# A change to a kernel

A Trainium2 kernel in raw Bass. Each change is traced through the code before it is run; then its result is given, and at the end why.

## The inputs

From the reference program:

~~~python
D_MODEL = 1024
BATCH = 1
SEQ = 256
DEPTH = 2
GRID_W = 64
CTX_LEN = 256
N_MIXERS = 2
N_A_LAYERS = (DEPTH + 1) // 2
N_B_LAYERS = DEPTH // 2
D_FF = 2816
N_MOD = 9
EPS = 1e-6
ROPE_BASE = 10000.0
Q_BLOCK = 128
NEG_INF = -1e30
A_HEADS = 8
A_HEAD_DIM = 64
A_V_DIM = 2 * A_HEAD_DIM
A_QKV_COLS = 3 * A_HEADS * A_V_DIM
A_WIDTH = A_HEADS * A_V_DIM
B_Q_HEADS = 16
B_KV_HEADS = 4
B_HEAD_DIM = 64
B_GROUP = B_Q_HEADS // B_KV_HEADS
B_QKV_COLS = (B_Q_HEADS + 2 * B_KV_HEADS) * B_HEAD_DIM
B_WIDTH = B_Q_HEADS * B_HEAD_DIM
WINDOW = 128
BAND_BLOCK = 128
HEAD_DIM = 64
NORM_EPS = 1e-6
RWKV_HEADS = 8
RWKV_WIDTH = RWKV_HEADS * HEAD_DIM
RWKV_DECAY_RANK = 64
RWKV_ICLR_RANK = 64
RWKV_GATE_RANK = 128
RWKV_GN_EPS = 64e-5
NSA_Q_HEADS = 8
NSA_KV_GROUPS = 2
NSA_CMP_LEN = 32
NSA_CMP_STRIDE = 16
NSA_CMP_HIDDEN = 256
NSA_SEL_BLOCK = 64
NSA_SEL_TOPN = 16
NSA_WINDOW = 512
NSA_FORCE_SCORE = 1e9
SWA_Q_HEADS = 8
SWA_KV_HEADS = 2
SWA_WINDOW = 128
REL_BUCKETS = 32
PEER_HEADS = 8
def setup_inputs(seed=0):
    out = dict(first_inputs(seed))
    for name, value in second_inputs(seed + 1).items():
        if name != "x":
            out[name + "_2"] = value
    return out
def setup_inputs(seed=0):
    import zlib
    import numpy as np
    out = dict(_drawn_inputs(seed))
    spreads = {}
    factors = {'b_q_gain': 6.371,
     'b_k_gain': 6.087,
     'b_sink': 8.0,
     'ln2_w_2': 3.203,
     'lnf_w_2': 2.844,
     'rwkv_k_k_2': 4.841,
     'rwkv_ln_w_2': 4.67,
     'rwkv_ln_b_2': 4.17,
     'nsa_pe_k_2': 7.796,
     'swa_sinks_2': 7.122}
    for name, (base, spread) in spreads.items():
        noise = np.random.default_rng([zlib.crc32(name.encode()), seed]).standard_normal(out[name].shape)
        drawn = base * np.exp(spread * noise) if base else spread * noise
        out[name] = __import__('jax').numpy.asarray(drawn.astype(out[name].dtype))
    for name, factor in factors.items():
        out[name] = (out[name] * factor).astype(out[name].dtype)
    return out
~~~

## The kernel

This version passes the check below. Parts that the changes do not touch are left out, as marked.

~~~python
import math
from contextlib import ExitStack
import numpy as np
import concourse.bass as bass
from concourse import mybir
P = 128
F32 = mybir.dt.float32
F32R = mybir.dt.float32r
U32 = mybir.dt.uint32
I32 = mybir.dt.int32
ALU = mybir.AluOpType
ACT = mybir.ActivationFunctionType
AX = mybir.AxisListType.X
D = 1024
DC = D // P
LAT, CTX = 256, 256
TOK = LAT + CTX
FF = 2816
FC = FF // P
NMOD = 9
# ... lines 21 to 30 left out
CH = 64
GN_EPS = 64e-5
DECAY = -math.exp(-0.5)
N_CMP, CMP_LEN, CMP_STRIDE = 15, 32, 16
PEER_H, PEER_K, NKEYS = 8, 16, 128
# ... lines 36 to 38 left out
W_TILE = 16
W_SLOTS = 3
GROUP = W_TILE // 2
SPLITS = 4
HALF = FC // 2
HALF_GROUPS = HALF * (2 * DC + DC) // GROUP
GATED_GROUPS = 2 * HALF * DC // GROUP
ABREAST = 4
assert GROUP == DC
IN = dict(rw=0, nq=1792, nkc=2304, nvc=2432, nks=2560, nvs=2688, nkw=2816, nvw=2944, ngate=3072,
# ... lines 49 to 54 stand in the diff
        if len(plan) % W_TILE + width > W_TILE:
            while len(plan) % W_TILE:
                plan.append(None)
        plan.append((name, layer, row, col, width))
        plan.extend(["+"] * (width - 1))
    def align():
        while len(plan) % W_TILE:
            plan.append(None)
    def ffn(which, layer):
# ... lines 64 to 73 stand in the diff
                        add(f"ffn_{which}_wi", layer, k * P, half * FF + j * P)
            for m in range(DC):
                for f in range(part, part + HALF):
                    add(f"ffn_{which}_wo", layer, f * P, m * P)
    def square(name, layer, cols, rows=D, abreast=1):
# ... lines 79 to 87 left out
    for half in range(2):
# ... lines 89 to 134 left out
    while len(plan) % W_TILE:
        plan.append(None)
# ... lines 137 to 146 stand in the diff
W_TILES = len(PLAN) // W_TILE
def columns(widths):
    at, out = 0, {}
# ... lines 150 to 153 left out
VEC_AT, N_VEC = columns([
    ("ada_b", 2 * NMOD * DC), ("a_q_gain", 1), ("a_k_gain", 1), ("a_subln", 1), ("b_q_gain", 1),
    ("b_k_gain", 1), ("ln1", 2 * DC), ("ln2", 2 * DC), ("lnf", DC), ("mu", 2 * 14), ("w0", 2 * RC), ("a0", 2 * RC),
    ("k_k", 2 * RC), ("k_a", 2 * RC), ("r_k", 2 * RC), ("ln_w", 2 * RC), ("ln_b", 2 * RC), ("pe_k", 2 * 16),
# ... lines 158 to 166 stand in the diff
    n = np.maximum(dist, 0)
    nf = np.maximum(n, 16).astype(np.float32)
    large = 16 + (np.log(nf / 16) / math.log(128 / 16) * 16).astype(np.int32)
    return np.where(n < 16, n, np.minimum(large, 31))
def constants():
    c = np.zeros((P, N_CONST), np.float32)
    def put(name, a):
        at, w = CONST_AT[name]
        c[:, at:at + w] = np.asarray(a, np.float32).reshape(P, w)
# ... lines 176 to 181 stand in the diff
    for m in range(P):
        if m % 32 < 16:
            rot[m + 16, m] = -1
# ... lines 185 to 207 left out
    put("iota", np.tile(np.arange(PEER_K), (P, 1)))
    fold = np.zeros((4, 2, N_CMP + 1, 2, N_CMP), np.float32)
# ... lines 210 to 212 left out
    put("carry", np.tile(np.arange(LAT) % CH != 0, (P, 1)))
    put("eps", np.full((P, 1), EPS))
    put("gn_eps", np.full((P, 1), GN_EPS))
    oh = np.zeros((33, 2, OH), np.float32)
    dist = 255 - np.arange(OH)
    for n, last in enumerate((256, 128)):
        oh[t5_bucket(dist), n, np.arange(OH)] = 1
        oh[32, n] = np.where((dist >= 0) & (dist < last), 0, NEG)
# ... lines 221 to 223 left out
    def __init__(self, sem, unit=1):
        self.sem, self.unit, self.seen = sem, unit, {}
    def due(self, eng, n=1):
        self.seen[id(eng)] = self.seen.get(id(eng), 0) + n
        return self.unit * self.seen[id(eng)]
class Ring:
    def __init__(self, full, free, bufs):
        self.full, self.free, self.bufs = full, free, bufs
        self.claimed, self.taken = 0, 0
    def given_back(self, n=1):
        return max(self.claimed + n - len(self.bufs), 0)
    def filled(self, n=1):
        return self.taken + n
    def coming(self):
        return self.bufs[self.claimed % len(self.bufs)]
    def claim(self):
        self.claimed += 1
        return self.bufs[(self.claimed - 1) % len(self.bufs)]
# ... lines 242 to 248 stand in the diff
            return ctx.enter_context(nc.semaphore(name))
        def sb(name, shape, dt=F32):
            return ctx.enter_context(nc.sbuf_tensor(name, shape, dt))
        def signal(name, unit=1):
            return Signal(sem(name), unit)
        def ring(name, bufs):
            return Ring(sem(name + "_full"), sem(name + "_free"), bufs)
        xT = sb("xT", [P, DC, TOK])
        hT = sb("hT", [P, DC, TOK])
        wt = sb("wt", [P, W_SLOTS, W_TILE * P])
        ada_t = sb("ada_t", [P, 2, D])
        cst = sb("cst", [P, N_CONST])
        vec = sb("vec", [P, N_VEC])
        mod = sb("mod", [P, 2, NMOD * DC, 2])
        silu_cc = sb("silu_cc", [P, 2, D])
        rstd = sb("rstd", [P, TOK])
        small = sb("small", [P, 64])
        mini = sb("mini", [P, 784])
        with ExitStack() as split:
            def part(name, *shape):
                return split.enter_context(nc.sbuf_tensor(name, [P, *shape], F32R))
# ... lines 270 to 280 left out
        ps = ctx.enter_context(nc.psum_tensor("ps", [P, 8, 512], F32))
        def const(name, i=0, w=None):
            at, width = CONST_AT[name]
            w = w or width
            return cst[:, at + i * w:at + (i + 1) * w]
        def v(name, i=0, w=1):
            at = VEC_AT[name][0] + i
# ... lines 288 to 294 stand in the diff
            def __call__(self, *shape):
                n = int(np.prod(shape))
                a = arena[:, self.at:self.at + n]
                self.at += n
# ... lines 299 to 302 left out
                return a.rearrange(f"p ({' '.join(names)}) -> p {' '.join(names)}",
# ... lines 304 to 310 stand in the diff
        cond_loaded = sem("cond_loaded")
        silu_done = sem("silu_done")
        mod_set = sem("mod_set")
        sq_ready = signal("sq_ready")
# ... lines 315 to 318 left out
        sum_ready = signal("sum_ready")
# ... lines 320 to 322 left out
        D_ = ring("psd", [ps[:, i, :] for i in range(4)])
        A_ = ring("psa", [ps[:, 4 + i, :] for i in range(4)])
# ... lines 325 to 340 left out
        class Weights:
            def __init__(self, pe):
                self.pe, self.at, self.owed, self.tile = pe, 0, 0, None
            def next(self, *key, width=1):
                while PLAN[self.at] in (None, "+"):
                    self.at += 1
                assert PLAN[self.at] == (*key, width), (PLAN[self.at], key, width)
                tile, b = divmod(self.at, W_TILE)
                if self.tile != tile:
                    self.pe.wait_ge(w_full[tile % W_SLOTS], 16 * (tile // W_SLOTS + 1))
                    if self.tile is not None:
                        self.owed += 1
                    self.tile = tile
                self.at += 1
                return wt[:, tile % W_SLOTS, b * P:(b + width) * P]
# ... lines 356 to 358 left out
            def wait_for(self, *key):
                tile = PLAN.index((*key, 1)) // W_TILE
                self.pe.wait_ge(w_full[tile % W_SLOTS], 16 * (tile // W_SLOTS + 1))
# ... lines 362 to 372 left out
        def make_mm(pe, W):
            def mm(o, lhsT, rhs, start=True, stop=True, inc=None, **kw):
                ins = pe.matmul(o, lhsT, rhs, start=start, stop=stop, **kw)
                if inc is not None:
                    ins.then_inc(inc, 1)
                elif W.owed and not start:
                    ins.then_inc(w_free, 1)
                    W.owed -= 1
                return ins
            return mm
        def pe_project(pe, W, mm, name, l, cols, T, ring_of, src, parts_ready=False):
# ... lines 384 to 392 left out
        def pe_norm(pe, mm, T):
            pe.wait_ge(A_.free, A_.given_back())
            bank = A_.claim()
            for k in range(DC):
                pe.wait_ge(sq_ready.sem, sq_ready.due(pe))
                mm(bank[:, 0:T], ones, hT[:, k, 0:T], k == 0, k == DC - 1, A_.full if k == DC - 1 else None)
        def act_part(act, k, T, sq=hT):
            act.wait_ge(res_ready.sem, res_ready.due(act))
            act.activation(sq[:, k, 0:T], xT[:, k, 0:T], ACT.Square).then_inc(part_ready.sem, 1)
        def dve_part(dve, step, k, T, sq=hT, total=None):
# ... lines 403 to 407 left out
            if k == DC - 2:
                part_ready.due(dve)
                dve.sem_inc(sum_ready.sem, 1)
# ... lines 411 to 415 left out
        def pe_parts(pe, mm, T, idle=0):
            pe.wait_ge(A_.free, A_.given_back())
            bank = A_.claim()
            pe.wait_ge(sum_ready.sem, sum_ready.due(pe))
# ... lines 420 to 435 left out
            step(act.activation(out_, out_, ACT.Exp, scale=-0.5))
# ... lines 437 to 443 stand in the diff
            for k in range(DC):
                dve.scalar_tensor_tensor(out=hT[:, k, 0:T], in0=xT[:, k, 0:T], scalar=v(gain, first + k),
                                         in1=rstd[:, 0:T], op0=ALU.mult, op1=ALU.mult).then_inc(h_ready.sem, 1)
        def modulate(act, l, which, T, k):
# ... lines 448 to 452 left out
        def dve_residual(dve, step, m, l, which, T, last, nxt=None):
# ... lines 454 to 469 left out
            else:
# ... lines 471 to 479 stand in the diff
        split_ring = ring("split", [(w_hi[:, i], w_lo[:, i]) for i in range(SPLITS)])
        w_hi_ready = signal("w_hi_ready")
        h_hi_ready = signal("h_hi_ready")
        raw_ready = signal("raw_ready")
        def groups_of(name, layer, cols, col=0):
            first = PLAN.index((name, layer, 0, col, 1))
            assert first % W_TILE == 0
            return range(first // GROUP, first // GROUP + cols // P * DC // GROUP)
        def raw_group(g):
            return wt[:, (g // 2) % W_SLOTS, (g % 2) * GROUP * P:(g % 2 + 1) * GROUP * P]
        class SplitHi:
            def __init__(self, act, groups, begun=0, ahead=SPLITS):
                self.act, self.left = act, list(groups)[begun:]
                for _ in range(ahead - begun):
                    self.ahead()
            def ahead(self):
                if self.left:
                    g = self.left.pop(0)
                    self.act.wait_ge(w_full[(g // 2) % W_SLOTS], 16 * (g // 2 // W_SLOTS + 1))
                    self.act.wait_ge(split_ring.free, split_ring.given_back())
                    hi, _ = split_ring.claim()
                    self.act.activation(hi, raw_group(g), ACT.Copy).then_inc(w_hi_ready.sem, 1)
        split_done = [0]
        class SplitLo:
            def __init__(self, dve, step, groups, begun=0, ahead=SPLITS, kept=None):
                self.dve, self.step, self.left, self.kept = dve, step, list(groups)[begun:], kept
                for _ in range(ahead - begun):
                    self.ahead()
            def ahead(self):
                if self.left:
                    g = self.left.pop(0)
                    self.dve.wait_ge(w_hi_ready.sem, w_hi_ready.due(self.dve))
                    hi, lo = split_ring.bufs[split_done[0] % SPLITS]
                    split_done[0] += 1
                    self.step(self.dve.tensor_tensor(lo, raw_group(g), hi.bitcast(F32), ALU.subtract))
                    self.dve.sem_inc(split_ring.full, 1)
                    if g % 2 and g != self.kept:
                        self.dve.sem_inc(w_free, 1)
        BEGUN = 2
        def with_next(groups, following):
            return [*groups, *(following[:BEGUN] if following else ())]
        class SplitWeights:
            def __init__(self, pe, W):
                self.pe, self.W, self.group, self.owed = pe, W, None, 0
            def next(self, *key, width=1):
                W = self.W
                while PLAN[W.at] in (None, "+"):
                    W.at += 1
                assert PLAN[W.at] == (*key, width), (PLAN[W.at], key)
                group, b = divmod(W.at, GROUP)
                if self.group != group:
                    self.pe.wait_ge(split_ring.full, split_ring.filled())
                    self.bufs = split_ring.take()
                    if self.group is not None:
                        self.owed += 1
                    self.group = group
                W.at += 1
                return [w[:, b * P:(b + width) * P] for w in self.bufs]
            def mm(self, o, pairs, start, stop, inc):
                for i, (a, b) in enumerate(pairs):
                    ins = self.pe.matmul(o, a, b, start=start and i == 0, stop=stop and i == len(pairs) - 1)
                if inc is not None:
                    ins.then_inc(inc, 1)
                elif self.owed and not start:
                    ins.then_inc(split_ring.free, 1)
                    self.owed -= 1
# ... lines 546 to 548 left out
        def keep_on(pe, bank, n):
            for _ in range(n):
                pe.matmul(bank, ones, cst[:, 0:512], start=True, stop=True)
        def three(a, b):
# ... lines 553 to 559 stand in the diff
                return hi
            for k in range(DC - 1):
# ... lines 562 to 570 stand in the diff
            for i in range(0, len(columns), 2):
                ws = [high(k, c, bank) for c, _, bank in columns[i:i + 2]]
                if i == 0:
                    pe.wait_ge(h_ready.sem, h_ready.due(pe))
                for hi, (_, r, bank) in zip(ws, columns[i:i + 2]):
                    SW.mm(bank[:, 0:T], ((hi, h_lo[:, k, 0:T]),), False, True, r.full)
        def pe_split_project(pe, SW, name, cols, T, r, abreast=0, before=lambda k: None):
            if abreast:
                pe.wait_ge(r.free, r.given_back(abreast))
                pe_by_chunk(pe, SW, [(c, r, r.claim()) for c in cols[:abreast]], T, lambda k, c: (name, 0, k * P, c),
                            before)
            for c in cols[abreast:]:
                pe.wait_ge(r.free, r.given_back())
                bank = r.claim()
                for k in range(DC):
                    SW.mm(bank[:, 0:T], three(SW.next(name, 0, k * P, c), h_parts(k, 0, T)), k == 0, k == DC - 1,
                          r.full if k == DC - 1 else None)
        def pool_ada(pool, blocks):
# ... lines 589 to 624 stand in the diff
                    if m // DC in (1, 4, 7):
                        step(dve.tensor_scalar(a, a, 1.0, None, ALU.add))
                    elif m // DC in (2, 8):
                        step(dve.tensor_scalar(a, a, 0.5, None, ALU.mult))
        def dve_low(dve, k, T):
            dve.wait_ge(h_hi_ready.sem, h_hi_ready.due(dve))
            dve.tensor_tensor(h_lo[:, k, 0:T], hT[:, k, 0:T], h_hi[:, k, 0:T].bitcast(F32),
# ... lines 632 to 663 stand in the diff
            for k in range(DC):
                act.wait_ge(xn_ready.sem, xn_ready.due(act))
                for r in range(T // LAT):
                    seg = slice(r * LAT, (r + 1) * LAT)
# ... lines 668 to 673 left out
        def dve_split_norm(dve, step, groups, l, sub, T, abreast=False):
            weights = SplitLo(dve, step, groups, BEGUN, BEGUN)
            dve.wait_ge(rstd_ready.sem, rstd_ready.due(dve))
            for k in range(DC + 2):
                if k < DC:
                    if k == DC - 1:
                        dve_scaled(dve, step, k, T, l, sub)
                    dve.tensor_tensor(hT[:, k, 0:T], hT[:, k, 0:T], rstd[:, 0:T], ALU.mult).then_inc(xn_ready.sem, 1)
# ... lines 682 to 693 left out
        hid_hi_ready = signal("hid_hi_ready")
        silu_ring = ring("silu", [hT[:, i, :] for i in range(3)])
# ... lines 696 to 710 stand in the diff
                        pe.wait_ge(r.free, r.given_back())
                        bank = r.claim()
# ... lines 713 to 716 left out
                for m in range(DC):
                    pe.wait_ge(D_.free, D_.given_back())
                    bank = D_.claim()
                    for f in range(HALF):
                        if m == 0:
                            pe.wait_ge(hid_ready.sem, hid_ready.due(pe))
                        w = SW.next(f"ffn_{which}_wo", l, (part + f) * P, m * P)
# ... lines 724 to 738 stand in the diff
                act.wait_ge(silu_ring.free, silu_ring.given_back())
                bank, s = A_.take(), silu_ring.claim()
                step(act.activation(s[:, 0:T], bank[:, 0:T], ACT.Silu))
                act.sem_inc(A_.free, 1)
                act.sem_inc(silu_ring.full, 1)
            def hidden(j):
                act.wait_ge(raw_ready.sem, raw_ready.due(act))
                act.activation(hid_hi[:, j, 0:T], hid_raw[:, 0:T], ACT.Copy).then_inc(hid_hi_ready.sem, 1)
# ... lines 747 to 765 left out
        def dve_ffn(dve, step, which, l, sub, T, following, ada=(), nxt=None, first=False):
            ada = 2 * ABREAST * [[]] + spread(ada, 2 * HALF_GROUPS - 2 * ABREAST - 4) + 4 * [[]]
            groups = with_next(ffn_groups(which, l), following)
# ... lines 769 to 809 left out
        def pe_heads(pe, SW, mm, name, cols):
            n = len(cols)
            for i in range(n + 2):
# ... lines 813 to 816 left out
                if 1 <= i <= n:
# ... lines 818 to 820 left out
                    mm(A_.claim(), bones, sq).then_inc(A_.full, 1)
                if i >= 2:
# ... lines 823 to 825 left out
                    mm(D_.claim()[:, 0:LAT], const("rot"), qn).then_inc(D_.full, 1)
        def act_heads(act, step, n, weights):
            for i in range(n + 1):
                if i < n:
# ... lines 830 to 834 left out
                    act.activation(raw, bank, ACT.Copy).then_inc(raw_ring.full, 1)
# ... lines 836 to 865 left out
                    step(dve.tensor_tensor(outs[i][:, 0:LAT], qn, const("cos"), ALU.mult))
# ... lines 867 to 871 left out
                    step(dve.tensor_tensor(tmp_a[:, 0:LAT], bank[:, 0:LAT], const("sin"), ALU.mult))
# ... lines 873 to 887 left out
        def act_a_qkv(act, step):
            weights = act_split_norm(act, A_QKV, 0, 1, TOK)
            act_heads(act, step, 16, weights)
# ... lines 891 to 896 stand in the diff
                      [a_gain] * 8 + [v("a_k_gain")] * 8, weights)
            for half in range(2):
                for _ in range(DC // 2):
                    weights.ahead()
                for t in range(4):
                    dve.wait_ge(D_.full, D_.filled())
                    bank = D_.take()
                    dve.tensor_copy(vA[:, t, half * 512:(half + 1) * 512], bank).then_inc(D_.free, 1)
# ... lines 905 to 933 left out
        SA, SB, SN = Attention("a"), Attention("b"), Attention("n")
        def keys_of(q):
            return (0, TOK) if q < QT else (LAT, TOK)
        def pe_a_attend(pe, W, mm):
            n = len(A_UNITS)
            for i in range(n + LAG + 1):
                if i < n:
# ... lines 941 to 945 left out
                    for c in range(2):
                        r = slice(c * HD, (c + 1) * HD)
                        mm(s[:, c, 0:k1 - k0], qT[r, h, q * P:(q + 1) * P], kT[r, h, k0:k1],
                           inc=SA.scored if c else None)
# ... lines 950 to 957 left out
                if i > LAG:
# ... lines 959 to 962 left out
                    pe.wait_ge(SA.kept, u + 1)
# ... lines 964 to 969 left out
        def act_a_attend(act):
            n = len(A_UNITS)
            for i in range(n + LAG):
                if i >= LAG:
# ... lines 974 to 977 left out
                    act.activation(turned[u % 4][:, 0:w // P, :],
                                   turn_banks[u % 2][:, 0:w].rearrange("p (a b) -> p a b", b=P),
                                   ACT.Copy).then_inc(SA.kept, 1)
# ... lines 981 to 1021 left out
        def pe_a_out(pe, W, mm):
            SW = SplitWeights(pe, W)
            def head_sum(h):
                if h < A_HEADS:
                    pe.wait_ge(A_.free, A_.given_back())
                    pe.wait_ge(sqo_ring.full, sqo_ring.filled())
                    mm(A_.claim(), ones, sqo_ring.take()).then_inc(A_.full, 1)
# ... lines 1029 to 1244 left out
        def pool_load_bias(pool):
            pool.wait_ge(f_copied.sem, f_copied.due(pool))
            by_row = bass.AP(by_query.tensor, P - 1, [[16 * OH - 1, P], [OH, 16], [1, 3 * P]])
# ... lines 1248 to 1272 left out
        LATER = [(name, t) for name in ("ka", "br", "kr") for t in range(2)]
# ... lines 1274 to 1367 left out
                step(dve.tensor_tensor_scan(lcum[:, m], const("carry"), ld[:, m], 0.0, ALU.mult, ALU.add))
# ... lines 1369 to 1398 left out
        def pe_rwkv_core(pe, W, mm, l):
            def gram(a, b, t):
                pe.wait_ge(D_.free, D_.given_back(2))
                banks = [D_.claim() for _ in range(2)]
                for u in range(4):
                    for c in range(2):
                        x = slice(t * P + c * CH, t * P + (c + 1) * CH)
                        for g, r in enumerate(ROWS):
                            mm(banks[g][ROWS[c], u * CH:(u + 1) * CH], a[r, u, x], b[r, u, x],
                               inc=D_.full if u == 3 and c else None)
# ... lines 1409 to 1415 left out
            coming = list(LATER)
# ... lines 1417 to 1444 left out
            for t in range(2):
# ... lines 1446 to 1450 left out
                for u in range(4):
                    for g in range(2):
                        f = slice((2 * u + g) * HD, (2 * u + g + 1) * HD)
                        for c, r in enumerate(ROWS):
                            mm(banks[c][ROWS[g], u * CH:(u + 1) * CH], atok[r, t, f], XT[t][g][r, u, :],
                               inc=A_.full if u == 3 and g else None)
# ... lines 1457 to 1598 left out
                mm(banks[m][:, LAT:2 * LAT], const("centre"), y_[:, m], inc=centred.sem)
# ... lines 1600 to 1697 left out
        K_ = ring("nsa_k", [ps[:, 4 + i, :] for i in range(3)])
# ... lines 1699 to 2060 left out
        def pe_merge(pe, W, mm, l):
# ... lines 2062 to 2086 left out
            for m in range(DC):
                if m == DC - 1:
                    pe.wait_ge(A_.free, A_.given_back())
                    first = A_.claim()
# ... lines 2091 to 2140 left out
            for x in range(2):
                mm(bank[:, x * P:(x + 1) * P], qc[:, x * P:(x + 1) * P], W.standing("peer_subkeys", l, 0, x * P),
                   inc=A_.full if x else None)
# ... lines 2144 to 2296 left out
        HEADS = [(t, h) for t in range(QT) for h in range(PEER_H)]
# ... lines 2298 to 2362 left out
        def act_peer_query(act, step, w=LAT):
# ... lines 2364 to 2383 left out
        def act_peer(act, step, l):
# ... lines 2385 to 2399 left out
            for i, (t, h) in enumerate(HEADS):
# ... lines 2401 to 2406 left out
                for s in range(h * PEER_K, (h + 1) * PEER_K):
# ... lines 2408 to 2413 left out
                    act.activation(diag[n % DIAGS], ident, ACT.Copy, scale=a[:, 1:2]).then_inc(diag_ready.sem, 1)
# ... lines 2415 to 2454 left out
        def dve_numbers(dve, step, l, t, h, first, n):
# ... lines 2456 to 2469 left out
            at = h * PEER_K + first
            step(dve.tensor_tensor(experts[:, t, at:at + n], digit[:, 0, some], digit[:, 1, some], ALU.add))
            dve.sem_inc(experts_ready.sem, 1)
        def dve_first_experts(dve, step, l):
            sq, half = [P, PEER_K, PEER_K], PEER_K // 2
# ... lines 2475 to 2510 left out
        def dve_peer(dve, step, l, base):
# ... lines 2512 to 2516 left out
            for i, (t, h) in enumerate(HEADS):
                coming = dve_experts(dve, step, l, *HEADS[i + 2]) if i + 2 < len(HEADS) else iter(())
# ... lines 2519 to 2542 left out
        def _(pe):
            W = Weights(pe)
            mm = make_mm(pe, W)
            def b_out():
# ... lines 2547 to 2549 left out
                keep_on(pe, D_.coming(), 4)
# ... lines 2551 to 2557 stand in the diff
                lambda: pe_a_attend(pe, W, mm),
# ... lines 2559 to 2585 left out
        def _(act):
            step = Stepper(act, act_chain)
            def b_out():
                load_ln_exp(act)
                weights = SplitHi(act, with_next(groups_of("b_w_o", 0, D), ffn_groups("post", 1)), ahead=1)
                for k in range(DC):
                    act.activation(h_hi[:, k, 0:LAT], oB[:, k, :], ACT.Copy).then_inc(h_hi_ready.sem, 1)
# ... lines 2593 to 2669 left out
                if n not in RUN_ON:
                    end_phase(dve)
# ... lines 2672 to 2677 stand in the diff
                    pool_a_attend(pool)
                if n == 6:
                    pool.dma_start(oh_sb, onehots).then_inc(oh_loaded.sem, 16)
# ... lines 2681 to 2685 left out
                    pool_copy_bias(pool)
# ... lines 2687 to 2693 stand in the diff
                    pool_ada(pool, ADA_PRE1)
# ... lines 2695 to 2697 left out
                if n not in RUN_ON:
# ... lines 2699 to 2708 stand in the diff
            sp.wait_ge(phase_done, 4 * max(phases.values()))
            sp.dma_start(out, hT[:, :, 0:LAT]).then_inc(out_done.sem, 16)
            sp.wait_ge(out_done.sem, 16)
def pack(inputs):
# ... lines 2713 to 2720 left out
    vecs = np.zeros((P, N_VEC), np.float32)
    def put(name, a):
        at, w = VEC_AT[name]
        vecs[:, at:at + w] = a.reshape(P, w)
# ... lines 2725 to 2730 left out
    for name, key in (("ln1", "ln1_w_2"), ("ln2", "ln2_w_2"), ("lnf", "lnf_w_2"), ("mu", "rwkv_mu_2"),
                      ("w0", "rwkv_w0_2"), ("a0", "rwkv_a0_2"), ("k_k", "rwkv_k_k_2"), ("k_a", "rwkv_k_a_2"),
                      ("r_k", "rwkv_r_k_2"), ("ln_w", "rwkv_ln_w_2"), ("ln_b", "rwkv_ln_b_2")):
        put(name, rows(g[key]))
    for name, key in (("pe_k", "nsa_pe_k_2"), ("pe_v", "nsa_pe_v_2")):
# ... lines 2736 to 2750 left out
    for n, e in enumerate(PLAN):
        if isinstance(e, tuple):
            name, l, r, c, width = e
            b = arrays[name][l, r:r + P, c:c + width * P]
# ... lines 2755 to 2766 stand in the diff
    import concourse.bacc as bacc
# ... lines 2768 to 2777 left out
~~~

## The check

Each version is built for the chip and then run in the instruction-level simulator with its race detector on. The run must end, and the outputs must be finite and agree with the reference within bounds. A version can fail by a data race, a semaphore race, a deadlock, NaN or inf, wrong values, a read of memory that it has not written, or a refusal by the build. The simulator fills memory that was never written with NaN and refuses most reads of bytes that still belong to an earlier tile.

## Change 1, to the kernel above

~~~diff
--- before.py
+++ after.py
@@ -49,6 +49,9 @@
           sq=3096, sk=3608, sv=3736, gates=3864)
 MIX_ORDER = (12, 13, 4, 5, 6, 7, 0, 1, 2, 3, 8, 9, 10, 11)
 AFTER_MIX = {6: "rwkv_wa", 0: "rwkv_g2"}
+def ABREAST_OF(which, layer):
+    columns = [(half, j) for j in range(ABREAST) for half in range(2)]
+    return columns[:-1] if (which, layer) == ("pre", 0) else columns
 def weight_plan():
     plan = []
     def add(name, layer, row, col, width=1):
@@ -64,10 +67,15 @@
         align()
         for part in range(0, FC, HALF):
             if part == 0:
+                columns = ABREAST_OF(which, layer)
                 for k in range(DC):
-                    for j in range(ABREAST):
-                        for half in range(2):
-                            add(f"ffn_{which}_wi", layer, k * P, half * FF + j * P)
+                    for half, j in columns:
+                        add(f"ffn_{which}_wi", layer, k * P, half * FF + j * P)
+                    while len(plan) % GROUP:
+                        plan.append(None)
+                if len(columns) < 2 * ABREAST:
+                    for k in range(DC):
+                        add(f"ffn_{which}_wi", layer, k * P, FF + (ABREAST - 1) * P)
             for j in range(part or ABREAST, part + HALF):
                 for half in range(2):
                     for k in range(DC):
@@ -137,10 +145,10 @@
     return plan
 PLAN = weight_plan()
 ADA_BLOCKS = NMOD * DC
-ADA_HELD = 11
+STRIP_BUFS = 5
+STRIPS_BEFORE = {0: (0,), 1: (1, 2), 2: (3, 4), 3: (5,), 4: (6, 7)}
 def spread(items, places):
     return [items[len(items) * p // places:len(items) * (p + 1) // places] for p in range(places)]
-ADA_FIRST = [(0, i * DC + k) for k in range(DC) for i in range(2)]
 ADA_PRE0 = [(0, m) for m in range(2 * DC, ADA_BLOCKS)]
 ADA_POST0 = [(1, m) for m in range(6 * DC)]
 ADA_PRE1 = [(1, m) for m in range(6 * DC, ADA_BLOCKS)]
@@ -158,9 +166,10 @@
     ("pe_v", 2 * 16), ("b_sink", B_HEADS), ("swa_sink", 2 * 8), ("lambda", 4 * HD), ("rel", 16)])
 LEVELS = 6
 CONST_AT, N_CONST = columns([
-    ("ident", P), ("ones", P), ("bones", P), ("centre", P), ("rot", P), ("sel", 2 * P), ("cos", LAT), ("sin", LAT),
+    ("ones", P), ("eps", 1), ("gn_eps", 1), ("strips", 2), ("ident", P), ("bones", P), ("centre", P), ("rot", P), ("sel", 2 * P), ("cos", LAT), ("sin", LAT),
     ("level", LEVELS * CH), ("before", CH), ("same", CH), ("upto", P), ("window", QT * TOK), ("cmp", QT * N_CMP),
-    ("iota", PEER_K), ("carry", LAT), ("fold", 2 * N_CMP), ("eps", 1), ("gn_eps", 1)])
+    ("iota", PEER_K), ("carry", LAT), ("fold", 2 * N_CMP)])
+N_FIRST = CONST_AT["ident"][0]
 OH = 512
 OH_AT, N_OH = columns([("nsa", OH), ("swa", OH)])
 def t5_bucket(dist):
@@ -176,6 +185,7 @@
     i, j = np.arange(P)[:, None], np.arange(P)[None, :]
     put("ident", i == j)
     put("ones", np.ones((P, P)))
+    put("strips", i % 32 == np.arange(2)[None, :])
     put("bones", i // HD == j // HD)
     put("centre", (i == j) - (i // HD == j // HD) / np.float32(HD))
     rot = np.zeros((P, P))
@@ -242,7 +252,7 @@
     def take(self):
         self.taken += 1
         return self.bufs[(self.taken - 1) % len(self.bufs)]
-def model_kernel(nc, wstream, adastream, cond, vecs, consts, onehots, tokens, peer_uv, out):
+def model_kernel(nc, wstream, adastream, adafirst, cond, cond_cols, vecs, consts, onehots, tokens, peer_uv, out):
     ctx = ExitStack()
     with ctx:
         def sem(name):
@@ -288,7 +298,6 @@
             return vec[:, at:at + w]
         ident, ones, bones = const("ident"), const("ones"), const("bones")
         eps = const("eps")
-        FIRST_LOADS = 3
         class Carve:
             def __init__(self, at=0):
                 self.at = at
@@ -304,7 +313,12 @@
                                    **dict(zip(names[1:], shape[1:])))
         scratch = nc.dram_tensor("bias_by_distance", (16, OH), F32, kind="Internal").ap()
         by_query = nc.dram_tensor("bias_by_query", (P, 16 * OH), F32, kind="Internal").ap()
-        loaded = signal("loaded", 16)
+        ones_loaded, vec_loaded, cst_loaded = sem("ones_loaded"), sem("vec_loaded"), sem("cst_loaded")
+        cols_loaded, cols_ready = sem("cols_loaded"), sem("cols_ready")
+        tok_loaded = [sem(f"tok_loaded{i}") for i in range(2)]
+        strip_loaded = [sem(f"strip_loaded{i}") for i in range(STRIP_BUFS)]
+        strip_full, strip_copied = signal("strip_full"), signal("strip_copied")
+        strip_added = signal("strip_added")
         w_full = [sem(f"w_full{i}") for i in range(W_SLOTS)]
         w_free = sem("w_free")
         phase_done = sem("phase_done")
@@ -437,7 +451,10 @@
         def act_squares(act, step, T):
             load_ln_exp(act)
             for k in range(DC):
+                if k % (DC // 2) == 0:
+                    act.wait_ge(tok_loaded[k // (DC // 2)], 16)
                 act.activation(hT[:, k, 0:T], xT[:, k, 0:T], ACT.Square).then_inc(sq_ready.sem, 1)
+            act.wait_ge(ones_loaded, 16)
             act_parts(act, step, T)
         def dve_norm(dve, T, gain, first):
             dve.wait_ge(rstd_ready.sem, rstd_ready.due(dve))
@@ -471,9 +488,12 @@
                 ins.then_inc(D_.free, 1)
         SPLIT_END = 2 * DC * TOK + 2 * SPLITS * GROUP * P
         A0 = Carve(SPLIT_END)
-        ada_held = [A0(D) for _ in range(ADA_HELD)]
+        strip_w = [A0(DC, 2 * P) for _ in range(STRIP_BUFS)]
+        A0(D)
         ada_junk = A0(D)
-        held_full = [sem(f"held_full{i}") for i in range(ADA_HELD)]
+        strip_parts = mini[:, 0:2 * P]
+        cols = mini[:, 4 * P:6 * P].rearrange("p (k c) -> p k c", c=32)
+        strip_bank = ps[:, 3, :]
         ada_full = [sem(f"ada_full{i}") for i in range(2)]
         ada_free = sem("ada_free")
         ada_loaded, ada_worked = [0], [0]
@@ -553,7 +573,7 @@
             return (a[0], b[0]), (a[0], b[1]), (a[1], b[0])
         def h_parts(k, t0, t1):
             return h_hi[:, k, t0:t1], h_lo[:, k, t0:t1]
-        def pe_by_chunk(pe, SW, columns, T, key, before=lambda k: None):
+        def pe_by_chunk(pe, SW, columns, T, key, before=lambda k: None, amid=lambda k: None, behind=lambda k: None):
             def high(k, c, bank):
                 hi, lo = SW.next(*key(k, c))
                 SW.mm(bank[:, 0:T], ((hi, h_hi[:, k, 0:T]), (lo, h_hi[:, k, 0:T])), k == 0, False, None)
@@ -562,9 +582,11 @@
                 before(k)
                 pe.wait_ge(h_hi_ready.sem, h_hi_ready.due(pe))
                 ws = [high(k, c, bank) for c, _, bank in columns]
+                amid(k)
                 pe.wait_ge(h_ready.sem, h_ready.due(pe))
                 for hi, (_, _, bank) in zip(ws, columns):
                     SW.mm(bank[:, 0:T], ((hi, h_lo[:, k, 0:T]),), False, False, None)
+                behind(k)
             k = DC - 1
             before(k)
             pe.wait_ge(h_hi_ready.sem, h_hi_ready.due(pe))
@@ -589,36 +611,20 @@
             for l, m in blocks:
                 n = ada_loaded[0]
                 ada_loaded[0] += 1
-                if n < ADA_HELD:
-                    pool.dma_start(ada_held[n], adastream[l * ADA_BLOCKS + m]).then_inc(held_full[n], 16)
-                else:
-                    i = n - ADA_HELD
-                    if i >= 2:
-                        pool.wait_ge(ada_free, ADA_HELD + i - 1)
-                    pool.dma_start(ada_t[:, i % 2, :], adastream[l * ADA_BLOCKS + m]).then_inc(ada_full[i % 2], 16)
+                if n >= 2:
+                    pool.wait_ge(ada_free, n - 1)
+                pool.dma_start(ada_t[:, n % 2, :], adastream[l * ADA_BLOCKS + m]).then_inc(ada_full[n % 2], 16)
         def dve_ada(dve, step, blocks):
             for l, m in blocks:
                 n = ada_worked[0]
                 ada_worked[0] += 1
-                if n < ADA_HELD:
-                    w = ada_held[n]
-                    dve.wait_ge(held_full[n], 16)
-                else:
-                    i = n - ADA_HELD
-                    w = ada_t[:, i % 2, :]
-                    dve.wait_ge(ada_full[i % 2], 16 * (i // 2 + 1))
+                w = ada_t[:, n % 2, :]
+                dve.wait_ge(ada_full[n % 2], 16 * (n // 2 + 1))
                 for r, product in ((0, ada_junk), (1, w)):
                     step(dve.tensor_tensor_reduce(product, w, silu_cc[:, r, :], 1.0, 0.0, ALU.mult, ALU.add,
                                                   mod[:, l, m, r:r + 1]))
                 dve.sem_inc(ada_free, 1)
-                if (l, m) in ADA_FIRST:
-                    a, b = mod[:, l, m, :], v("ada_b", l * ADA_BLOCKS + m)
-                    if m < DC:
-                        step(dve.tensor_scalar(a, a, b, None, ALU.add))
-                    else:
-                        step(dve.tensor_scalar(a, a, b, 1.0, ALU.add, ALU.add))
-                        dve.sem_inc(mod_set, 1)
-                elif m % DC == DC - 1:
+                if m % DC == DC - 1:
                     a = mod[:, l, m + 1 - DC:m + 1, :]
                     bias = v("ada_b", l * ADA_BLOCKS + m + 1 - DC, DC).unsqueeze(2).to_broadcast([P, DC, 2])
                     step(dve.tensor_tensor(a, a, bias, ALU.add))
@@ -632,32 +638,79 @@
                               ALU.subtract).then_inc(h_ready.sem, 1)
         def dve_xn(dve, k, T):
             dve.tensor_tensor(hT[:, k, 0:T], xT[:, k, 0:T], rstd[:, 0:T], ALU.mult).then_inc(xn_ready.sem, 1)
+        def pe_strip(pe, mm, i):
+            pe.wait_ge(mod_set, i)
+            pe.wait_ge(strip_loaded[i % STRIP_BUFS], 16 * (i // STRIP_BUFS + 1))
+            for k in range(DC):
+                r = slice(k % 4 * 32, k % 4 * 32 + 32)
+                mm(strip_bank[r, 0:2 * P], cols[:, k, :], strip_w[i % STRIP_BUFS][:, k, :], k < 4, k >= 4,
+                   strip_full.sem if k == DC - 1 else None)
+        def pe_strip_sum(pe, mm):
+            pe.wait_ge(strip_copied.sem, strip_copied.due(pe))
+            for half in range(2):
+                mm(strip_bank[:, 2 * P + 2 * half:2 * P + 2 * half + 2], strip_parts[:, half * P:(half + 1) * P],
+                   const("strips"), inc=strip_added.sem if half else None)
+        def act_strip(act, step):
+            act.wait_ge(strip_full.sem, strip_full.due(act))
+            step(act.activation(strip_parts, strip_bank[:, 0:2 * P], ACT.Copy))
+            act.sem_inc(strip_copied.sem, 1)
+        def dve_strip(dve, step, i):
+            dve.wait_ge(strip_added.sem, strip_added.due(dve))
+            at = strip_bank[:, 2 * P:2 * P + 4]
+            dve.tensor_scalar(mod[:, 0, i, :], at[:, 0:2], v("ada_b", i), None, ALU.add)
+            step(dve.tensor_scalar(mod[:, 0, DC + i, :], at[:, 2:4], v("ada_b", DC + i), 1.0, ALU.add, ALU.add))
+            dve.sem_inc(mod_set, 1)
+        def pe_first_norm(pe, mm, T):
+            for _ in range(16):
+                pe.matmul(D_.coming()[:, 0:P], ones, ones, start=True, stop=True)
+            pe.wait_ge(A_.free, A_.given_back())
+            bank = A_.claim()
+            pe.wait_ge(sum_ready.sem, sum_ready.due(pe))
+            mm(bank[:, 0:T], ones, rstd[:, 0:T], True, False)
+            pe.wait_ge(sq_ready.sem, sq_ready.due(pe, DC))
+            mm(bank[:, 0:T], ones, hT[:, DC - 1, 0:T], False, True, A_.full)
+            pe.wait_ge(cols_ready, 1)
+            for i in range(2):
+                pe_strip(pe, mm, i)
+                pe_strip_sum(pe, mm)
         def dve_first_norm(dve, step, groups, T):
-            dve.wait_ge(silu_done, 1)
-            dve.wait_ge(loaded.sem, loaded.due(dve, FIRST_LOADS))
-            dve_ada(dve, step, ADA_FIRST[:4])
-            weights = SplitLo(dve, step, groups, ahead=1)
+            for k in range(1, DC - 1):
+                dve.wait_ge(sq_ready.sem, sq_ready.due(dve, 2 if k == 1 else 1))
+                step(dve.tensor_tensor(rstd[:, 0:T], hT[:, 0, 0:T] if k == 1 else rstd[:, 0:T], hT[:, k, 0:T], ALU.add))
+            dve.sem_inc(sum_ready.sem, 1)
             dve.wait_ge(rstd_ready.sem, rstd_ready.due(dve))
             dve_xn(dve, 0, T)
+            dve.wait_ge(vec_loaded, 16)
+            dve_strip(dve, step, 0)
+            weights = SplitLo(dve, step, groups, ahead=1)
             dve_xn(dve, 1, T)
+            dve_strip(dve, step, 1)
             for k in range(DC):
-                if 2 <= k + 1 < DC:
-                    dve_ada(dve, step, ADA_FIRST[2 * k + 2:2 * k + 4])
-                    dve_xn(dve, k + 1, T)
                 dve_low(dve, k, T)
                 if k < DC - 1:
                     weights.ahead()
+                if k + 2 < DC:
+                    dve_xn(dve, k + 2, T)
+                    dve_strip(dve, step, k + 2)
+            dve.wait_ge(silu_done, 1)
             return weights
         def act_first_norm(act, step, groups, T):
             act_squares(act, step, T)
-            weights = SplitHi(act, groups, 0, BEGUN)
+            act_strip(act, step)
+            weights = SplitHi(act, groups, 0, 1)
+            act_strip(act, step)
+            weights.ahead()
             for k in range(DC):
                 act.wait_ge(xn_ready.sem, xn_ready.due(act))
                 act.wait_ge(mod_set, k + 1)
                 step(modulate(act, 0, 0, T, k))
                 act.activation(h_hi[:, k, 0:T], hT[:, k, 0:T], ACT.Copy).then_inc(h_hi_ready.sem, 1)
+                if k + 2 < DC:
+                    act_strip(act, step)
                 if k < DC - BEGUN:
                     weights.ahead()
+            act.wait_ge(cond_loaded, 16)
+            act.activation(silu_cc[:, :, :], silu_cc[:, :, :], ACT.Silu).then_inc(silu_done, 1)
             return weights
         def act_split_norm(act, groups, l, sub, T, abreast=False):
             weights = SplitHi(act, groups, BEGUN, BEGUN)
@@ -696,15 +749,24 @@
         hid_raw = hT[:, 3, :]
         A_QKV, B_QKV = groups_of("a_w_qkv", 0, 3 * D), groups_of("b_w_qkv", 0, D + 512)
         def ffn_groups(which, l):
-            return groups_of(f"ffn_{which}_wi", l, 3 * FF)
+            return groups_of(f"ffn_{which}_wi", l, 3 * FF + (2 * ABREAST - len(ABREAST_OF(which, l))) * P)
         def pe_ffn(pe, W, mm, which, l, T, idle=0, first=False):
             SW = SplitWeights(pe, W)
             if first:
-                pe_norm(pe, mm, T)
+                pe_first_norm(pe, mm, T)
             for r in (A_, D_):
                 pe.wait_ge(r.free, r.given_back(ABREAST))
-            abreast = [(half * FF + j * P, r, r.claim()) for j in range(ABREAST) for half, r in ((0, A_), (1, D_))]
-            pe_by_chunk(pe, SW, abreast, T, lambda k, c: (f"ffn_{which}_wi", l, k * P, c))
+            abreast = [(half * FF + j * P, r, r.claim()) for half, j in ABREAST_OF(which, l) for r in ((A_, D_)[half],)]
+            key = lambda k, c: (f"ffn_{which}_wi", l, k * P, c)
+            if first:
+                pe_by_chunk(pe, SW, abreast, T, key, amid=lambda k: k + 2 < DC and pe_strip(pe, mm, k + 2),
+                            behind=lambda k: k + 2 < DC and pe_strip_sum(pe, mm))
+                bank = D_.claim()
+                for k in range(DC):
+                    w = SW.next(*key(k, FF + (ABREAST - 1) * P))
+                    SW.mm(bank[:, 0:T], three(w, h_parts(k, 0, T)), k == 0, k == DC - 1, D_.full if k == DC - 1 else None)
+            else:
+                pe_by_chunk(pe, SW, abreast, T, key)
             for part in range(0, FC, HALF):
                 for j in range(part or ABREAST, part + HALF):
                     for half, r in ((0, A_), (1, D_)):
@@ -724,15 +786,16 @@
                         SW.mm(bank[:, 0:T], three(w, (hid_hi[:, f, 0:T], hid_lo[:, f, 0:T])), f == 0, f == HALF - 1,
                               D_.full if f == HALF - 1 else None)
             SW.close()
+            if first:
+                pe.wait_ge(cst_loaded, 16)
             pe_parts(pe, mm, T, idle)
         def added_at(g):
             return [m for m in range(DC) if ((m + 1) * HALF - 1) // GROUP == g % HALF_GROUPS - GATED_GROUPS]
         def act_ffn(act, step, which, l, sub, T, following, first=False):
             groups = with_next(ffn_groups(which, l), following)
             if first:
-                act.wait_ge(cond_loaded, 16)
-                act.activation(silu_cc[:, :, :], silu_cc[:, :, :], ACT.Silu).then_inc(silu_done, 1)
-                act.wait_ge(loaded.sem, loaded.due(act, FIRST_LOADS))
+                act.wait_ge(cols_loaded, 16)
+                act.activation(cols, cols, ACT.Silu).then_inc(cols_ready, 1)
             weights = act_first_norm(act, step, groups, T) if first else act_split_norm(act, groups, l, sub, T, True)
             def silu():
                 act.wait_ge(A_.full, A_.filled())
@@ -891,6 +954,7 @@
             for _ in range(2 * DC // 2):
                 weights.ahead()
         def dve_a_qkv(dve, step):
+            dve.wait_ge(cst_loaded, 16)
             step(dve.tensor_scalar(a_gain, v("a_q_gain"), SCALE, None, ALU.mult))
             weights = dve_split_norm(dve, step, A_QKV, 0, 1, TOK)
             dve_heads(dve, step, [qT[:, i] for i in range(8)] + [kT[:, i] for i in range(8)],
@@ -2551,7 +2615,7 @@
                 pe_split_project(pe, SW, "b_w_o", range(0, D, P), LAT, D_, 4)
                 SW.close()
                 pe_parts(pe, mm, LAT, 4)
-            pe.wait_ge(loaded.sem, loaded.due(pe, FIRST_LOADS))
+            pe.wait_ge(ones_loaded, 16)
             stages = [
                 lambda: pe_ffn(pe, W, mm, "pre", 0, TOK, 4, True),
                 lambda: pe_a_qkv(pe, W, mm),
@@ -2672,6 +2736,7 @@
         @block.gpsimd
         def _(pool):
             step = Stepper(pool, pool_chain)
+            pool.wait_ge(strip_loaded[(DC - 1) % STRIP_BUFS], 16 * ((DC - 1) // STRIP_BUFS + 1))
             pool.dma_start(silu_cc[:, :, :], cond).then_inc(cond_loaded, 16)
             for n in range(N_STAGES):
                 if n == 2:
@@ -2687,7 +2752,7 @@
                 if n == 10:
                     pool_load_bias(pool)
                 if n == 0:
-                    pool_ada(pool, ADA_FIRST + ADA_PRE0)
+                    pool_ada(pool, ADA_PRE0)
                 if n == 4:
                     pool_ada(pool, ADA_POST0)
                 if n == 5:
@@ -2699,10 +2764,21 @@
                     end_phase(pool)
         @block.sync
         def _(sp):
-            sp.dma_start(vec[:, :], vecs).then_inc(loaded.sem, 16)
-            sp.dma_start(cst[:, :], consts).then_inc(loaded.sem, 16)
-            sp.dma_start(xT[:, :, :], tokens).then_inc(loaded.sem, 16)
+            sp.dma_start(cst[:, 0:N_FIRST], consts[:, 0:N_FIRST]).then_inc(ones_loaded, 16)
+            sp.dma_start(mini[:, 4 * P:6 * P], cond_cols).then_inc(cols_loaded, 16)
+            for i in range(2):
+                half = slice(i * DC // 2, (i + 1) * DC // 2)
+                sp.dma_start(xT[:, half, :], tokens[:, half, :]).then_inc(tok_loaded[i], 16)
+            sp.dma_start(vec[:, :], vecs).then_inc(vec_loaded, 16)
             for n in range(W_TILES):
+                for i in STRIPS_BEFORE.get(n, ()):
+                    if i >= STRIP_BUFS:
+                        sp.wait_ge(strip_full.sem, i - STRIP_BUFS + 1)
+                    buf = i % STRIP_BUFS
+                    sp.dma_start(strip_w[buf], adafirst[i].rearrange("p (k c) -> p k c", c=2 * P)
+                                 ).then_inc(strip_loaded[buf], 16)
+                if n == W_SLOTS:
+                    sp.dma_start(cst[:, N_FIRST:], consts[:, N_FIRST:]).then_inc(cst_loaded, 16)
                 if n >= W_SLOTS:
                     sp.wait_ge(w_free, n - W_SLOTS + 1)
                 sp.dma_start(wt[:, n % W_SLOTS, :], wstream[n]).then_inc(w_full[n % W_SLOTS], 16)
@@ -2755,12 +2831,18 @@
             t, at = divmod(n, W_TILE)
             w[t, :, at * P:at * P + b.shape[1]] = b
     ada = np.asarray(g["ada_w"]).reshape(2, D, ADA_BLOCKS, P).transpose(0, 2, 3, 1).reshape(2 * ADA_BLOCKS, P, D)
+    by_row = np.asarray(g["ada_w"])[0].reshape(DC, P, NMOD, DC, P)
+    first = by_row[:, :, :2].transpose(3, 1, 0, 2, 4).reshape(DC, P, DC * 2 * P)
+    cond_cols = np.zeros((P, DC, 32), np.float32)
+    for i, name in enumerate(("c", "c_ctx")):
+        cond_cols[:, :, i] = np.asarray(g[name]).reshape(DC, P).T
     cond = np.broadcast_to(np.stack([np.asarray(g["c"]).reshape(D), np.asarray(g["c_ctx"]).reshape(D)]), (P, 2, D))
     tok = np.concatenate([np.asarray(g["x"])[0], np.asarray(g["ctx"])[0]], 0)
     tokens = np.ascontiguousarray(tok.T.reshape(DC, P, TOK).transpose(1, 0, 2))
     c, oh = constants()
     return {
-        "wstream": w, "adastream": np.ascontiguousarray(ada), "cond": np.ascontiguousarray(cond), "vecs": vecs, "consts": c, "onehots": oh, "tokens": tokens,
+        "wstream": w, "adastream": np.ascontiguousarray(ada), "adafirst": np.ascontiguousarray(first), "cond": np.ascontiguousarray(cond),
+        "cond_cols": cond_cols.reshape(P, DC * 32), "vecs": vecs, "consts": c, "onehots": oh, "tokens": tokens,
         "peer_uv": np.concatenate([np.asarray(g["peer_u_2"]), np.asarray(g["peer_v_2"])], 2).reshape(2 * EXPERTS, 2 * D),
     }
 def kernel(**inputs):
~~~

### Trace

1. Hunks in order.
   - `ABREAST_OF`: drops (half 1, j 3) for ("pre", 0).
   - `ffn` plan: 7 blocks plus a pad per k, then 8 blocks of the dropped column.
   - `ADA_HELD` and `ADA_FIRST` go; `STRIP_BUFS` and `STRIPS_BEFORE` come.
   - Constants are reordered, with `strips` and `N_FIRST` added.
   - New inputs `adafirst` and `cond_cols`.
   - `loaded` is split into `ones_loaded`, `vec_loaded`, `cst_loaded`, `tok_loaded`, with `cols_loaded` and strip semaphores added.
   - `strip_w` takes the place of `ada_held`; `mini` holds parts and columns; `strip_bank` is PSUM bank 3.
   - `pe_by_chunk` gains `amid` and `behind`; `dve_ada` is simplified.
   - The first norm is rewritten, `pe_ffn` has a first branch, the SP queue and `pack` change.

2. Space. `ada_held` and junk took 11*1024 + 1024 = 12288 words. Now 5 * 8 * 256 = 10240, plus `A0(D)` and the junk, is 12288, so `ada_junk` does not move. In `mini`, parts use 0:256 and columns 512:768 of 784. Left-out users of `mini` cannot be checked.

3. Can ring D_ hand bank 3 to a projection while strips use it? Abreast claims are A_ j0..3 and D_ j0..2, so D_ gives banks 0, 1, 2. Warm-up matmuls use `D_.coming()`, bank 0. The norm takes A_ bank 4, and `given_back(4)` on A_ then asks for 1. The separate `D_.claim()` takes bank 3 after k = 7. The k = 7 `h_hi_ready` follows ACT's wait for `mod_set` 8, which follows DVE's last strip read. The bank is handed over in order.

4. Within one strip, PE writes columns 0:256 and raises `strip_full`. ACT copies, then increments `strip_copied`; PE waits for it before the sums at 256:260, then DVE waits on `strip_added`. PE's next strip begins with `pe.wait_ge(mod_set, i)`. No two engines touch bank 3 together.

5. Are the accumulation flags right? k = 0..3 start in quadrants 0..3, and k = 4..7 add in the same quadrants. The Trainium skill (PSUM) says a first matmul clears bits only in the bank and quadrants that it writes. So quadrant 1's start leaves quadrant 0's sum accumulating. The later sums use start=True on disjoint columns, which clears bits and keeps data. Output rows 0/32/64/96 with M = 32 are legal column tiles.

6. Values. Row 32q + r of the parts holds condition r. `i % 32 == arange(2)` sums the four quadrants, giving [128, 2] per half. `first` is (m, p, k, s, c), which matches `(p (k c))` with c = 256. Half 0 goes to `mod[:,0,i]`, half 1 plus 1.0 to `DC+i`, as the removed code did. `cond_cols` pads with zeros and Silu(0) = 0. ADA_PRE0 starts at m = 16, so the per-eight bias rule covers it.

7. First dve_strip instruction: it has no increment, but the second is stepped before `mod_set`. The Trainium skill calls the VectorE queue strict FIFO, and the two write separate columns. ACT's later wait stands behind the completion of the second instruction on that in-order pipe.

8. Norm sum. DVE waits `sq_ready` 2, 3, ..., 7 and adds squares 0..6 into `rstd`; PE adds ones times that, waits for 8, and adds square 7. All DC terms appear once. `hT[7]` is overwritten only after `rstd_ready`, behind `A_.full`.

9. Run k = 0. ACT makes h_hi 0. PE's high pass runs, then `amid` issues strip 2 with `mod_set` 2 already there. DVE does low 0, group 1, xn 2, then waits `strip_added` 3. ACT copies strip 2, PE sums it in `behind`. No wait points back. At k = 5 strip 7 goes the same way; k = 6, 7 have none. Seven columns in the last pass give pairs 2, 2, 2, 1. ACT splits 2 + 6 = 8 groups and DVE 1 + 7 = 8. ACT's fifth split claim at k = 2 waits for one free, posted by PE at k = 1.

10. SP queue. Strip 5 waits `strip_full` 1, strips 6 and 7 wait 2 and 3. The third strip needs tile 0 only, already loaded. Pool waits `strip_loaded[2]` 32, which is strip 7. Each reused semaphore's second DMA follows consumption of its first.

11. Constants. PE and ACT wait `ones_loaded` before ones and eps. `keep_on`, reading `cst[:,0:512]`, would come through `pe_parts`, after `cst_loaded`. DVE waits for it in `dve_a_qkv`. ACT and Pool would be ordered through these; their left-out lines cannot be read.

12. Group count. The old FFN had 66 groups; the new one has 8 + 1 + 58 = 67, matching `3 * FF + P`. The last group is 66, even. `if g % 2 and g != self.kept` therefore gives no `w_free` for tile 33, whose other half is padding, and the list goes on with the next square's groups. Is this fatal? From there `w_free` is one lower, so tile n loads once n-2 is freed instead of n-3. It only delays: DVE's own order has read tile 33 before it frees 34, so slot reuse stays safe. A split phase in which DVE frees each tile, none `kept`, frees tile n-1 without needing tile n, so it proceeds. PE's direct phase, going to n, has posted n-2 at a non-start matmul in n-1, if a chain exists there. The last SP wait, W_TILES-3, is reached if nothing else is withheld. `standing`, `close` and the `wait_for` and `kept` callers are left out, so a phase needing three tiles cannot be excluded.

13. Do the unchanged `ahead` calls reach one more group? The list is 69 entries, 8 taken in the norm. `dve_ffn` makes 2 * HALF_GROUPS = 66 places, and if each calls `ahead` once, 8 + 66 exceeds 69 with `if self.left` guarding. The calling lines are left out. A shift of one index still leaves lead under a ring of four.

14. Ada slots: `ada_free` n-1 before block n, `ada_full` 16*(n//2+1); both fit two slots. DVE waits `silu_done` before its first `dve_ada`.

15. Weighing. The new bank sharing, strips and split loads close. The one real defect seen is the missing `w_free` from the odd group count, which shrinks three weight slots to two and would show as a deadlock if a left-out phase needs three. The riskiest new access is PE's write of bank 3 at `D_.claim()`, closed by `act.wait_ge(mod_set, k + 1)` before `h_hi_ready`. The forecast leans slightly to a pass, with deadlock as the main alternative.

Verdict before the run: it passes the check (chance of passing: 57 in 100).

### Result

The version deadlocked.

~~~text
DeadlockException: Deadlock detected!
simulate(): machine quiescent with 11 timeline(s) still parked — deadlock:
  Core 0: PE waits for SP, SP waits for PE.
  Core 0: PE is stuck at I-12583 (EventSemaphore, just before kernel.py:389): w_full2 (Sem117) is 1072 and must be >= 1088. SP I-43610 (DMACopy, kernel.py:2784) would add 16, but SP is stuck at it; 19 more instructions would add to it.
  Core 0: SP is stuck at I-43610 (DMACopy, kernel.py:2784): w_free (Sem118) is 200 and must be >= 201. PE I-12643 (Matmult, kernel.py:389) would add 1, but comes 49 instructions after I-12583, where PE is stuck; 60 more instructions would add to it.
  Core 0: ACT is stuck at I-24378 (Activation, kernel.py:2251): psa_full (Sem136) is 252 and must be >= 253. PE I-12584 (Matmult, kernel.py:389) would add 1, but comes 1 instruction after I-12583, where PE is stuck; 170 more instructions would add to it.
  Core 0: DVE is stuck at I-36140 (Max, kernel.py:2494): subs_ready (Sem232) is 0 and must be >= 1. ACT I-24381 (EventSemaphore, j
~~~

## Trying a fix

Step 12 found this fault: SP stands at `w_free` 200 of 201, one short for tile 203, and PE needs that tile (`w_full2` 1072 of 1088). `SplitLo` must release tile 33 after group 66; doing it there keeps the new plan.

~~~diff
--- before.py
+++ after.py
@@ -534,5 +534,5 @@
                     self.step(self.dve.tensor_tensor(lo, raw_group(g), hi.bitcast(F32), ALU.subtract))
                     self.dve.sem_inc(split_ring.full, 1)
-                    if g % 2 and g != self.kept:
+                    if (g % 2 or PLAN[(g + 1) * GROUP] is None) and g != self.kept:
                         self.dve.sem_inc(w_free, 1)
         BEGUN = 2
~~~

Group 67 is padding, so DVE now posts one release after its stepped read of group 66, and ACT has read that group by then. The count at the stuck wait becomes 201. Other printed split ranges have even counts and should gain no release. A left-out range with a padded odd half would gain one, and faults after tile 203 could still show; both look unlikely. Chance of passing: 89 in 100.

The patched version passed the check.

The run confirms that the added release in `SplitLo` clears the deadlock and that no second fault shows; the patched version was not run on a chip. The patch cures the fault: it restores the credit for tile 33 after the stepped read of its only group. It gives up no overlap and no part of the change. The forecast guessed at left-out split ranges, and the pass bears that out only for this plan.

## Why change 1 failed

The rule comes from the kernel's own counting: each tile but the last three must give one release, because `sp.wait_ge(w_free, n - W_SLOTS + 1)` counts from the first tile, so after one missing release every later wait needs the release of one tile more. The old even count of 66 groups ended the list on an odd group and so protected the same line. A chip would hang too: the Trainium skill (Debugging Trainium Hangs) names an unsatisfiable semaphore wait as a cause; not run.

The trace in hindsight. Step 12 found the missing release, then went wrong at "It only delays". It showed that slot reuse stays safe, but left open whether PE must hold two tiles while asking for a third, and made progress depend on "if a chain exists there". Printed code speaks against that assumption. `Weights.next` waits for the new tile before `self.owed += 1`. `make_mm` posts `w_free` only with no `inc` and `not start`. The printed `peer_subkeys` matmuls use the default start, so they post nothing; the body of `standing` is left out, but its name makes a held tile likely. A permanently lost credit, with three slots in all, should have led the forecast; step 15 instead leaned to a pass.

The group count of 67 and the even last group were right.

To carry over. When a change makes a weight list end halfway through a tile, check that the release keyed on the tile's second half still fires. Treat a missing credit as permanent, and look for a consumer that needs every slot before it next posts.
